# A change to a kernel

A Trainium2 kernel in Tile. Each change is traced through the code before it is run; then its result is given, and at the end why.

## The inputs

From the reference program:

~~~python
D_MODEL = 2048
BATCH = 1
SEQ = 256
DEPTH = 2
N_MIXERS = 2
N_A = (DEPTH + 1) // 2
N_B = DEPTH // 2
S5_WIDTH = D_MODEL
S5_GROUP = 16
S5_GROUPS = S5_WIDTH // S5_GROUP
S5_STATE = 64
S5_DT_MIN = 1e-3
S5_DT_MAX = 1e-1
LRU_WIDTH = ((4 * D_MODEL // 3 + 255) // 256) * 256
LRU_BLOCKS = 16
LRU_BLOCK = LRU_WIDTH // LRU_BLOCKS
LRU_C = 8.0
CONV_WIDTH = 4
FFN_HIDDEN = ((8 * D_MODEL // 3 + 255) // 256) * 256
N_MOD = 6
EPS = 1e-6
kernel_name = "adaln_hybrid_s5_rglru_swiglu"
~~~

The reference program's inputs, by name, type and shape:

~~~text
x: float32 [1, 256, 2048]
c: float32 [1, 2048]
norm_g: float32 [2, 2, 2048]
w_ada: float32 [2, 2048, 12288]
b_ada: float32 [2, 12288]
s5_w_in: float32 [1, 2048, 2048]
s5_lam_re: float32 [1, 128, 64]
s5_lam_im: float32 [1, 128, 64]
s5_log_dt: float32 [1, 128]
s5_b_re: float32 [1, 128, 64, 16]
s5_b_im: float32 [1, 128, 64, 16]
s5_c_re: float32 [1, 128, 16, 64]
s5_c_im: float32 [1, 128, 16, 64]
s5_d: float32 [1, 2048]
s5_w_glu: float32 [1, 2048, 4096]
lru_w_in: float32 [1, 2048, 5632]
lru_conv_w: float32 [1, 4, 1, 2816]
lru_conv_b: float32 [1, 2816]
lru_w_rg: float32 [1, 16, 176, 176]
lru_b_rg: float32 [1, 2816]
lru_w_ig: float32 [1, 16, 176, 176]
lru_b_ig: float32 [1, 2816]
lru_lam: float32 [1, 2816]
lru_w_out: float32 [1, 2816, 2048]
ffn_w_gu: float32 [2, 2048, 11264]
ffn_w_down: float32 [2, 5632, 2048]
final_g: float32 [2048]
~~~

## The kernel

This version passes the check below. Parts that the changes do not touch are left out, as marked.

~~~python
import math
from contextlib import ExitStack
import numpy as np
import concourse.bass as bass
import concourse.tile as tile
from concourse import mybir
from concourse._compat import with_exitstack
from concourse.masks import make_identity
F32 = mybir.dt.float32
F32R = mybir.dt.float32r
I32 = mybir.dt.int32
AF = mybir.ActivationFunctionType
ALU = mybir.AluOpType
ADD, SUB, MUL = ALU.add, ALU.subtract, ALU.mult
PSUM = bass.MemoryType.PSUM
P = 128
T = 256
MAGIC = 12582912.0
LOG2E = 1.4426950408889634
LN2_HI = 0.693359375
LN2_LO = -2.12194440e-4
TWO_PI_A = 6.28125
TWO_PI_B = 0.0019350051879882812
TWO_PI_C = 2.0 * math.pi - TWO_PI_A - TWO_PI_B
PI_LIM = 3.1415925
def bc(ap, axis, n):
    ap = ap.unsqueeze(axis)
    shape = list(ap.shape)
    shape[axis] = n
    return ap.to_broadcast(shape)
# ... lines 31 to 54 left out
class S5:
    def __init__(self, nc, const, gen, ps, lam, bcd, ident):
        self.nc, self.const, self.gen, self.ps = nc, const, gen, ps
        self.lam, self.bcd, self.ident = lam, bcd, ident
        self.work = None
        self.gt = {}
        self.bct = {}
    def load(self):
        self.lam_t = self.const.tile([P, 4, 64], F32, name="s5lam")
        self.nc.sync.dma_start(self.lam_t, self.lam)
    def load_bc(self, t):
        if t < 16:
            bct = self.gen.tile([P, 4, 4, 16], F32, tag="bct", bufs=2, name=f"bct{t}")
            self.nc.sync.dma_start(bct, self.bcd[t])
            self.bct[t] = bct
    def prep(self, w):
        nc, c = self.nc, self.const
        v, s = nc.vector, nc.scalar
        N = 64
        lr, li, ldt, self.dsk = (self.lam_t[:, i] for i in range(4))
        self.ag = c.tile([P, 2, N, 4], F32, name="s5ag")
        self.al = c.tile([P, 3, N, 5], F32, name="s5al")
        self.dec = c.tile([P, N], F32, name="s5dec")
        self.ph = c.tile([P, 2, 2, N, 8], F32, name="s5ph")
        self.gs = c.tile([P, 2, 4, 4, 32], F32, name="s5gs")
        self.ls = [c.tile([P, 2, 4, 5, 32], F32, name=f"s5ls{i}") for i in range(4)]
        self.d0 = [c.tile([P, 4, 64], F32, name=f"s5d0{i}") for i in range(2)]
        self.pT = self.ps.tile([P, 4, 4, 32], F32, tag="pt", bufs=1, name="s5pT")
# ... lines 83 to 87 left out
        def one(nm):
            return w.tile([P, N], F32, tag=nm, name=nm)
        def two(nm):
            return w.tile([P, 2, N], F32, tag=nm, name=nm)
        mm = w.tile([P, 2, N, 4], F32, name="prm")
        nn = w.tile([P, 2, N, 4], F32, name="prn")
# ... lines 94 to 97 left out
            def wide(x):
                if not k:
                    return bc(x, 1, 2)
                return bc(x, 2, k)
# ... lines 102 to 110 left out
        def normalise(a):
            m = mm[:, :, :, 0]
            v.tensor_tensor(m, a, a, MUL)
            v.tensor_tensor(m[:, 0], m[:, 0], m[:, 1], ADD)
            v.tensor_scalar(m[:, 0], m[:, 0], -0.5, 1.5, MUL, ADD)
            v.tensor_tensor(a, a, bc(m[:, 0], 1, 2), MUL)
# ... lines 117 to 195 left out
    def gen_gl(self, t):
        if t >= 16:
            return
        nc, g = self.nc, self.gen
        e = nc.gpsimd
        bct = self.bct.pop(t)
        sl = slice(4 * t, 4 * t + 4)
        B = [bct[:, i] for i in range(2)]
        C = [bct[:, 2 + i] for i in range(2)]
        m = [g.tile([P, 4, 5, 16], F32, tag=f"gm{i}", bufs=1, name=f"gm{i}_{t}") for i in range(2)]
        def prod(out, a, pw, n):
            e.tensor_tensor(out[:, :, 0:n], bc(a, 2, n), bc(pw, 3, 16), MUL)
        agr, agi = self.ag[:, 0, sl], self.ag[:, 1, sl]
        alr, ali, aln = (self.al[:, i, sl] for i in range(3))
        for (x, pr, pi, dst, n, op1, pi2, op2) in (
                (C, alr, ali, self.ls[t % 4], 5, SUB, aln, SUB),
                (B, agr, agi, self.gs, 4, SUB, agi, ADD)):
            for ri, (u, w_, op) in enumerate(((pr, pi, op1), (pi2, pr, op2))):
                prod(m[0], x[0], u, n)
                prod(m[1], x[1], w_, n)
                for h in range(2):
                    pp = slice(64 * h, 64 * h + 64)
                    e.tensor_tensor(dst[pp, ri, :, :, 16 * h:16 * h + 16], m[0][pp, :, 0:n], m[1][pp, :, 0:n], op)
    def gen_p(self, t):
        if t >= 16:
            return
        nc, g = self.nc, self.gen
        sl = slice(4 * t, 4 * t + 4)
        pt = g.tile([P, 2, 4, 8, 8], F32, tag="pt", bufs=2, name=f"pt{t}")
        lo = [bc(self.ph[:, i, 0, sl], 2, 8) for i in range(2)]
        hi = [bc(self.ph[:, i, 1, sl], 3, 8) for i in range(2)]
        for i, e in ((0, nc.gpsimd), (1, nc.vector if self.work else nc.gpsimd)):
            if e is nc.gpsimd:
                pm = [g.tile([P, 4, 8, 8], F32, tag=f"pm{j}", bufs=1, name=f"pm{i}{j}_{t}") for j in range(2)]
            else:
                pm = self.work.tile([P, 2, 4, 8, 8], F32, tag="sm", bufs=1, name=f"pm{i}_{t}")
                pm = [pm[:, 0], pm[:, 1]]
            e.tensor_tensor(pm[0], lo[0], hi[i], MUL)
            e.tensor_tensor(pm[1], lo[1], hi[1 - i], MUL)
            e.tensor_tensor(pt[:, i], pm[0], pm[1], ADD if i else SUB)
        d0 = self.d0[t % 2]
        nc.scalar.activation(d0[:, :, 1:64], bc(self.dec[:, sl], 2, 63), AF.Copy)
        self.gt.setdefault(t, {}).update(pt=pt, d0=d0)
    def gen2(self, t):
        if t >= 16:
            return []
        nc, g = self.nc, self.gen
        gs, ls, pt = self.gs, self.ls[t % 4], self.pT
        d = self.gt.setdefault(t, {})
        def tr(i):
            if i == 0:
                d["G"] = g.tile([P, 2, 4, 128], F32, tag="G", bufs=2, name=f"G{t}")
            pg = self.ps.tile([P, 4, 128], F32, tag="pg", bufs=1, name=f"pg{t}_{i}")
            for r in range(4):
                nc.tensor.transpose(pg[:, r], gs[:, i, r], self.ident)
            nc.scalar.activation(d["G"][:, i], pg, AF.Copy)
        def tt(r, i):
            for q in range(4):
                nc.tensor.matmul(pt[32 * q:32 * q + 32, r, q:4], gs[:, i, r, 3], ls[:, i, r, 0:4 - q],
                                 start=(i == 0), stop=(i == 1), tile_position=(0, 32 * q), skip_group_check=True)
        def ev():
            d["T"] = g.tile([P, 4, 4, 32], F32, tag="T", bufs=3, name=f"T{t}")
            for r in range(4):
                nc.vector.scalar_tensor_tensor(d["T"][:, r], self.ident.rearrange("p (q c) -> p q c", c=32),
                                               self.dsk[:, 4 * t + r:4 * t + r + 1], pt[:, r], MUL, ADD)
        o = [lambda: tr(0)]
        o += [lambda r=r: (tt(r, 0), tt(r, 1)) for r in range(4)]
        return o + [lambda: (ev(), tr(1))]
    def u2(self, t, u):
        nc = self.nc
        U = self.work.tile([P, 4, 64], F32, tag="U2", bufs=2, name=f"U2_{t}")
        for r in range(4):
            for q in range(4):
                nc.scalar.activation(U[32 * q:32 * q + 32, r], u[32 * r:32 * r + 32, 64 * q:64 * q + 64], AF.Copy)
        self.gt[t]["U"] = U
    def states(self, t):
# ... lines 272 to 276 left out
        G, U = d["G"], d["U"]
        st = {}
        def mm(i, rr):
            if i == 0 and rr == 0:
                st["pv"] = self.ps.tile([P, 2, 4, 64], F32, tag="pv", bufs=1, name=f"pv{t}")
            for r in (rr, rr + 1):
                nc.tensor.matmul(st["pv"][:, i, r], G[:, i, r], U[:, r], start=True, stop=True)
        def chain():
# ... lines 285 to 287 left out
            def wt(nm):
                return w.tile([P, 2, T], F32, tag=nm, bufs=1, name=f"{nm}_{t}")
# ... lines 290 to 296 left out
            S = w.tile([P, 2, 4, 64], F32, tag="S", bufs=1, name=f"S_{t}")
# ... lines 298 to 304 left out
    def outs(self, t, done):
# ... lines 306 to 310 left out
        st = {}
        def rnd(q, j):
            U, S, Tt = d["U"], d["S"], d["T"]
            if q == 0 and j == 0:
                st["py"] = self.ps.tile([P, 4, 64], F32, tag="py", bufs=1, name=f"py{t}")
            py = st["py"]
            k = 32 * (q + 1)
            for r in range(4):
# ... lines 319 to 322 left out
                else:
                    nc.tensor.matmul(py[o, q, 1:64], ls[:, j - 1, r, q + 1], S[:, j - 1, r, 0:63],
                                     start=False, stop=(j == 2), tile_position=(0, 32 * r), skip_group_check=True)
        def fin():
            del self.gt[t]
            done(t, st["py"].rearrange("p a b -> p (a b)"))
        return [lambda q=q: (rnd(q, 0), rnd(q, 1), rnd(q, 2)) for q in range(4)] + [fin]
class Stream:
    def __init__(self, nc, raw, spl, items, nraw, npiece, cond, condz, ones, raw_mod):
        self.nc, self.raw, self.spl = nc, raw, spl
        self.items, self.nraw, self.npiece = items, nraw, npiece
        self.cond, self.condz, self.ones, self.mod = cond, condz, ones, raw_mod
        self.loaded = 0
        self.done = 0
        self.tiles = {}
        self.pieces = []
        self.live = 0
        self.part = 0
        self.ps = None
        self.ew = None
        self.bank = None
    def load(self, upto):
        while self.loaded < min(upto, len(self.items)):
            kind, ap, n = self.items[self.loaded]
            t = self.raw.tile([P, 2048], F32, tag="raw", name=f"raw{self.loaded}")
            nk = n if kind == "w" else 16
            self.nc.sync.dma_start(t[:, 0:nk * P], ap)
            self.tiles[self.loaded] = t
            self.loaded += 1
    def step(self):
        nc = self.nc
        i = self.done
        self.load(i + self.nraw)
        kind, _, n = self.items[i]
        t = self.tiles[i]
        if kind != "w":
            getattr(self, "ada_" + kind)(t, n)
            self.done += 1
            return
        h = (n + 1) // 2
        a, b = ((0, h), (h, n))[self.part]
        k = b - a
        wh = self.spl.tile([P, 8, P], F32R, tag="wh", name=f"wh{i}_{a}")
        wl = self.spl.tile([P, 8, P], F32R, tag="wl", name=f"wl{i}_{a}")
        src = t[:, a * P:b * P]
        dh = wh[:, 0:k].rearrange("p k m -> p (k m)")
        nc.scalar.activation(dh, src, AF.Copy)
        nc.vector.tensor_tensor(wl[:, 0:k].rearrange("p k m -> p (k m)"), src, dh.bitcast(F32), SUB)
        for j in range(k):
            self.pieces.append((wh[:, j], wl[:, j], j == k - 1))
        self.live += 1
        self.part += 1
        if self.part == 2:
            self.part = 0
            self.done += 1
    def ada_a(self, t, n):
        self.nc.vector.tensor_tensor_reduce(t, t, self.cond, 1.0, 0.0, MUL, ADD, self.mod[:, n:n + 1])
    def ada_g(self, t, n):
        self.nc.gpsimd.tensor_tensor(t, t, self.cond, MUL)
        self.nc.scalar.activation(t, t, AF.Copy, accum_out=self.mod[:, n:n + 1])
    def ada_p(self, t, n):
        nc = self.nc
        q = n % 4
        if q == 0:
            self.bank = self.ps.tile([P, 512], F32, tag="pa", bufs=1, name=f"pa{n}")
        for c in range(4):
            nc.tensor.matmul(self.bank[32 * c:32 * c + 32], self.condz[:, 4 * q + c], t[:, 512 * c:512 * c + 512],
                             start=(q == 0), stop=(q == 3), tile_position=(0, 32 * c), skip_group_check=True)
        if q == 3:
            rows = self.ew.tile([P, 512], F32, tag="par", bufs=1, name=f"par{n}")
            nc.scalar.activation(rows, self.bank, AF.Copy)
            pc = self.ps.tile([P, 4], F32, tag="pa", bufs=1, name=f"pc{n}")
            for j in range(4):
                nc.tensor.matmul(pc[:, j:j + 1], rows[:, j * P:j * P + P], self.ones[:, 0:1], start=True, stop=True)
            nc.vector.tensor_copy(self.mod[:, n - 3:n + 1], pc)
    def upto(self, n):
        while self.done < n:
            self.step()
    def ahead(self):
        while self.done < len(self.items) and (self.live < self.npiece or self.items[self.done][0] != "w"):
            self.step()
    def next(self):
        if not self.pieces:
            self.ahead()
        self.cur = self.pieces.pop(0)
        return self.cur[0], self.cur[1]
    def used(self):
        if self.cur[2]:
            self.live -= 1
            self.ahead()
    def take(self, n):
        while len(self.pieces) < n:
            self.step()
        out, self.pieces = self.pieces[:n], self.pieces[n:]
        return out
    def free(self, n):
        self.live -= n
        self.ahead()
class Model:
    def __init__(self, ctx, tc, d, out):
        self.ctx, self.tc, self.nc, self.d, self.out = ctx, tc, tc.nc, d, out
        self.side = []
    def pump(self, n=1):
        while self.side and n:
            try:
                next(self.side[0])
                n -= 1
            except StopIteration:
                self.side.pop(0)
    def mac(self, bank, w, x, first, last):
        mm = self.nc.tensor.matmul
        wh, wl = w
        if first:
            mm(bank, wh, x, start=True, stop=False, skip_group_check=True)
            mm(bank[:, 0], wl, x[:, 0], start=False, stop=False, skip_group_check=True)
        else:
            mm(bank[:, 0], wl, x[:, 0], start=False, stop=False, skip_group_check=True)
            mm(bank, wh, x, start=False, stop=last, skip_group_check=True)
    def product(self, ps, rhs, nk, name):
        bank = ps.tile([P, 2, T], F32, tag="mm", name=name)
        for k in range(nk):
            self.mac(bank, self.st.next(), rhs(k), k == 0, k == nk - 1)
            self.st.used()
        return bank
    def product2(self, ps, rhs, names):
        banks = [ps.tile([P, 2, T], F32, tag="mm", name=n) for n in names]
        w = self.st.take(32)
        for k in range(16):
            for i in range(2):
                self.mac(banks[i], w[16 * i + k][0:2], rhs(k), k == 0, k == 15)
            if k % 8 == 7:
                self.st.free(2)
        return banks
    def halves(self, pool, bank, dst, name):
        nc = self.nc
        lo = pool.tile([P, T], F32, tag="evlo", bufs=2, name=f"lo_{name}")
        nc.scalar.activation(lo, bank[:, 1], AF.Copy)
        nc.vector.tensor_tensor(dst, bank[:, 0], lo, ADD)
    def split(self, dst, src):
        self.nc.scalar.activation(dst[:, 0], src, AF.Copy)
        self.nc.vector.tensor_tensor(dst[:, 1], src, dst[:, 0].bitcast(F32), SUB)
    def mods(self, layer, which):
        b = layer * 96 + which * 16
        m = self.mod[:, b:b + 16]
        self.nc.vector.tensor_tensor(m, self.modr[:, b:b + 16], self.bada[:, b:b + 16], ADD)
        return m
    def scale(self, layer, which):
        sc = self.mods(layer, 3 * which + 1)
        self.sh = self.mods(layer, 3 * which)
        self.gsc = self.gscs[:, layer, which]
        self.nc.vector.scalar_tensor_tensor(self.gsc, sc, 1.0, self.ng[:, 2 * layer + which], ADD, MUL)
    def sq_add(self, k):
        nc = self.nc
        if k == 0:
            nc.scalar.activation(self.acc, self.X[:, k], AF.Square)
            return
        sq = self.sqp.tile([P, T], F32, tag="sq", bufs=2, name=f"sq{k}")
        nc.scalar.activation(sq, self.X[:, k], AF.Square)
        if k < 15:
            nc.vector.tensor_tensor(self.acc, self.acc, sq, ADD)
        self.sq = sq
    def rstd(self, ps, name):
        nc = self.nc
        bank = ps.tile([P, 2, T], F32, tag="nrm", bufs=1, name=f"nrm_{name}")
        pn = bank[:, 0, 0:2]
        for h in range(2):
            nc.tensor.matmul(pn[:, h:h + 1], self.acc[:, h * P:h * P + P], self.ones[:, 0:1], start=True, stop=False)
            nc.tensor.matmul(pn[:, h:h + 1], self.sq[:, h * P:h * P + P], self.ones[:, 0:1], start=False, stop=True)
        var = self.ew.tile([P, 2], F32, tag="var", bufs=1, name=f"var_{name}")
        rs = self.ew.tile([P, 2], F32, tag="rs", bufs=1, name=f"rs_{name}")
        nc.vector.tensor_scalar(var, pn, 1.0 / 2048.0, 1e-6, MUL, ADD)
        nc.gpsimd.tensor_tensor(rs, var, self.mhalf, ALU.pow)
        dg = self.ew.tile([P, 2, P], F32, tag="dgn", bufs=1, name=f"dgn_{name}")
        bank = ps.tile([P, 2, T], F32, tag="nrm", bufs=1, name=f"nrb_{name}")
        for h in range(2):
            nc.vector.tensor_scalar(dg[:, h], self.ident, rs[:, h:h + 1], None, MUL)
            nc.tensor.matmul(bank[:, 0, h * P:h * P + P], self.ones, dg[:, h], start=True, stop=True)
        return bank[:, 0]
    def modulate(self, ps, name):
        nc = self.nc
        ts = {}
        def scaled(k):
            ts[k] = self.ew.tile([P, T], F32, tag="nt1", bufs=4, name=f"nt{name}_{k}")
            nc.scalar.activation(ts[k], self.X[:, k], AF.Copy, scale=self.gsc[:, k:k + 1])
        for k in (1, 3, 5, 7):
            scaled(k)
        rs = self.rstd(ps, name)
        rsb = self.ew.tile([P, T], F32, tag="rsb", bufs=1, name=f"rsb_{name}")
        nc.scalar.activation(rsb, rs, AF.Copy)
        def norm(k):
            if k >= 16:
                return
            if k % 2:
                nc.gpsimd.tensor_tensor(ts[k], ts[k], rsb, MUL)
            else:
                ts[k] = self.ew.tile([P, T], F32, tag="nt0", bufs=2, name=f"nt{name}_{k}")
                nc.vector.scalar_tensor_tensor(ts[k], self.X[:, k], self.gsc[:, k:k + 1], rs, MUL, MUL)
            nc.scalar.activation(self.H[:, k, 0], ts[k], AF.Identity, bias=self.sh[:, k:k + 1])
        def low(k):
            nc.vector.scalar_tensor_tensor(self.H[:, k, 1], ts[k], self.sh[:, k:k + 1],
                                           self.H[:, k, 0].bitcast(F32), ADD, SUB)
        norm(0)
        norm(1)
        norm(2)
        for k in range(0, 16, 2):
            low(k)
            norm(k + 3)
            norm(k + 4)
            low(k + 1)
            if k + 9 < 16:
                scaled(k + 9)
    def rhs_h(self, k):
        return self.H[:, k]
    def ffn(self, layer, perm, nxt):
        nc, tc = self.nc, self.tc
        with ExitStack() as c:
            hp = c.enter_context(tc.tile_pool(name=f"ffn{layer}", bufs=1))
            ps = c.enter_context(tc.tile_pool(name=f"ffnps{layer}", bufs=4, space=PSUM))
            self.ew = hp
            self.modulate(ps, f"f{layer}")
            hid = hp.tile([P, 22, 2, T], F32R, name=f"hid{layer}")
            for half in range(2):
                for j in range(22):
                    nm = f"{layer}_{half}_{j}"
                    if j == 0 and half == 0:
                        bg, bu = self.product2(ps, self.rhs_h, [f"g{nm}", f"u{nm}"])
                    else:
                        bg = self.product(ps, self.rhs_h, 16, f"g{nm}")
                        bu = self.product(ps, self.rhs_h, 16, f"u{nm}")
                    g = hp.tile([P, T], F32, tag="g", bufs=2, name=f"gs{nm}")
                    u = hp.tile([P, T], F32, tag="u", bufs=2, name=f"us{nm}")
                    self.halves(hp, bg, g, f"g{nm}")
                    nc.scalar.activation(g, g, AF.Silu)
                    self.halves(hp, bu, u, f"u{nm}")
                    nc.vector.tensor_tensor(u, g, u, MUL)
                    self.split(hid[:, j], u)
                    self.pump()
                if half == 0:
                    g2 = self.mods(layer, 5)
                elif nxt:
                    self.scale(*nxt)
                for m in range(16):
                    nm = f"{layer}_{half}_{m}"
                    bd = self.product(ps, lambda k: hid[:, k], 22, f"d{nm}")
                    x = self.X[:, m]
                    t = hp.tile([P, T], F32, tag="dt", bufs=2, name=f"dt{nm}")
                    gm = g2[:, m:m + 1]
                    nc.vector.scalar_tensor_tensor(t, bd[:, 1], gm, x, MUL, ADD)
                    if perm and half == 1:
                        nc.vector.scalar_tensor_tensor(
                            x.rearrange("p (m q) -> p q m", q=4), bd[:, 0].rearrange("p (q m) -> p q m", q=4), gm,
                            t.rearrange("p (q m) -> p q m", q=4), MUL, ADD)
                    else:
                        nc.vector.scalar_tensor_tensor(x, bd[:, 0], gm, t, MUL, ADD)
                    if half == 1:
                        self.sq_add(m)
                    self.pump()
    def s5_layer(self):
        nc, tc, d = self.nc, self.tc, self.d
        st = self.st
        Y = self.X
        with ExitStack() as c:
            const = c.enter_context(tc.tile_pool(name="s5c", bufs=1))
            gen = c.enter_context(tc.tile_pool(name="s5g", bufs=1))
            s5ps = c.enter_context(tc.tile_pool(name="s5ps", bufs=1, space=PSUM))
            s5 = S5(nc, const, gen, s5ps, d["s5lam"], d["s5bc"], self.ident)
            s5.load()
            s5.load_bc(0)
            s5.load_bc(1)
            with tc.tile_pool(name="s5prep", bufs=1) as pw, tc.tile_pool(name="nps0", bufs=1, space=PSUM) as ps:
                st.ps, st.ew = ps, pw
                prep = s5.prep(pw)
                next(prep)
                nc.vector.memset(s5.pT, 0.0)
                for i in range(32):
                    st.step()
                    if i == 3:
                        nc.sync.dma_start(self.X, d["x"])
                    next(prep, None)
                    if i == 20:
                        for _ in prep:
                            pass
                        s5.gen_gl(0)
                        s5.gen_p(0)
                        s5.load_bc(2)
                        for f in s5.gen2(0):
                            f()
                    if i == 22:
                        for k in range(16):
                            self.sq_add(k)
                self.scale(0, 0)
            with tc.tile_pool(name="s5nrm", bufs=1) as pw, tc.tile_pool(name="nps1", bufs=1, space=PSUM) as ps:
                self.ew = pw
                self.modulate(ps, "s5")
                s5.gen_gl(1)
            s5.work = c.enter_context(tc.tile_pool(name="s5w", bufs=1))
            mm = c.enter_context(tc.tile_pool(name="s5mm", bufs=2, space=PSUM))
            st.ps, st.ew = mm, s5.work
            def gelu(t, py):
                nc.scalar.activation(Y[:, t], py, AF.Gelu_apprx_tanh)
            for t in range(18):
                fill = s5.outs(t - 2, gelu) + s5.states(t - 1) + s5.gen2(t + 1)
                if t < 16:
                    bank = mm.tile([P, T], F32, tag="mm", name=f"in{t}")
                    for k in range(16):
                        wh, wl = st.next()
                        h = self.H[:, k]
                        nc.tensor.matmul(bank, wh, h[:, 0], start=(k == 0), stop=False)
                        nc.tensor.matmul(bank, wh, h[:, 1], start=False, stop=False)
                        nc.tensor.matmul(bank, wl, h[:, 0], start=False, stop=(k == 15))
                        st.used()
                        n = -(-len(fill) // (16 - k))
                        for f in fill[:n]:
                            f()
                        fill = fill[n:]
                    s5.u2(t, bank)
                    s5.gen_p(t + 1)
                    s5.gen_gl(t + 2)
                    s5.load_bc(t + 3)
                for f in fill:
                    f()
                if t == 16:
                    for k in range(15):
                        self.split(self.H[:, k], Y[:, k])
            self.split(self.H[:, 15], Y[:, 15])
        with ExitStack() as c:
            wk = c.enter_context(tc.tile_pool(name="glu", bufs=1))
            ps = c.enter_context(tc.tile_pool(name="glups", bufs=4, space=PSUM))
            nc.sync.dma_start(self.X, d["x"])
            g1 = None
            for m in range(16):
                if m == 0:
# ... lines 655 to 662 left out
                v = wk.tile([P, T], F32, tag="v", bufs=2, name=f"vv{m}")
                g = wk.tile([P, T], F32, tag="g", bufs=2, name=f"gg{m}")
# ... lines 665 to 670 left out
    def lru_prep(self, const, pw):
        nc, d, v = self.nc, self.d, self.nc.vector
        self.prm = prm = const.tile([P, 8, 22], F32, name="lrup")
        nc.sync.dma_start(prm, d["lruv"])
        self.nh = const.tile([P, 2, 22], F32, name="lrunh")
        self.hb = const.tile([P, 2, 22], F32, name="lruhb")
# ... lines 677 to 679 left out
        z, w, q, sm, a = (pw.tile([P, 22], F32, name=f"lp{i}") for i in range(5))
        v.tensor_scalar(z, lam, -1.0, None, MUL)
        v.tensor_tensor(a, lam, z, ALU.min)
        yield from exp_ops(nc, [pw.tile([P, 22], F32, name=f"lex{i}") for i in range(7)], w, a)
# ... lines 684 to 694 left out
        v.scalar_tensor_tensor(sm, z, 0.0, sm, ALU.max, ADD)
        v.tensor_scalar(self.nh[:, 0], sm, -2.0, None, MUL)
        v.tensor_scalar(self.nh[:, 1], sm, -4.0, None, MUL)
    def lru_layer(self):
        nc, tc, d = self.nc, self.tc, self.d
        v, s, e = nc.vector, nc.scalar, nc.gpsimd
        with ExitStack() as c:
            big = c.enter_context(tc.tile_pool(name="lrub", bufs=1))
            ps = c.enter_context(tc.tile_pool(name="lrups", bufs=4, space=PSUM))
            prm = self.prm
            xb = big.tile([P, 22, T], F32, name="xb")
            xr = [big.tile([P, T + 4], F32, name=f"xr{i}") for i in range(2)]
            for i in range(2):
                v.memset(xr[i][:, 0:4], 0.0)
            with tc.tile_pool(name="lrun", bufs=1) as nw:
                self.ew = nw
                self.modulate(ps, "lru")
            wk = c.enter_context(tc.tile_pool(name="lruw", bufs=1))
            offs = [0]
            for j in range(22):
                offs.append(offs[-1] + len(lru_ks(j)))
            wri = {}
            def load_ri(j):
                if j < 22:
                    n = offs[j + 1] - offs[j]
                    wri[j] = wk.tile([P, 4, 2, P], F32, tag="wri", bufs=2, name=f"wri{j}")
                    nc.sync.dma_start(wri[j][:, 0:n], d["lruri"][:, offs[j]:offs[j + 1]])
            load_ri(0)
            load_ri(1)
            R = [dict() for _ in range(22)]
            G = [dict() for _ in range(22)]
            def wt(nm, j, bufs):
                return wk.tile([P, T], F32, tag=nm, bufs=bufs, name=f"{nm}{j}")
            def r0(j):
                ks = lru_ks(j)
                w = wri.pop(j)
                R[j]["ps"] = ps.tile([P, 2, T], F32, tag="ri", bufs=2, name=f"ri{j}")
                for i in range(2):
                    for a, k in enumerate(ks):
                        nc.tensor.matmul(R[j]["ps"][:, i], w[:, a, i], xb[:, k],
                                         start=(a == 0), stop=(a == len(ks) - 1))
                load_ri(j + 2)
            def r1(j):
                r = R[j]
                for nm in ("tr", "ti", "tau", "ex"):
                    r[nm] = wt(nm, j, 4 if nm != "tr" else 2)
                for i, nm in enumerate(("tr", "ti")):
                    s.activation(r[nm], r["ps"][:, i], AF.Tanh, bias=self.hb[:, i, j:j + 1], scale=0.5)
                for i, (nm, f) in enumerate((("tau", AF.Tanh), ("ex", AF.Exp))):
                    n = self.nh[:, i, j:j + 1]
                    s.activation(r[nm], r["tr"], f, bias=n, scale=n)
            def r2(j):
                r = R[j]
                r["a"] = wt("av", j, 4)
                tau, ex, a = r["tau"], r["ex"], r["a"]
                v.tensor_scalar(ex, ex, 0.5, 0.5, MUL, ADD)
                v.scalar_tensor_tensor(r["ti"], r["ti"], 1.0, xb[:, j], ADD, MUL)
                v.scalar_tensor_tensor(a, tau, -1.0, ex, ADD, MUL)
                v.scalar_tensor_tensor(ex, a, 2.0, ex, ADD, MUL)
                v.scalar_tensor_tensor(a, tau, 1.0, ex, ADD, MUL)
            def r3(j):
                if j % 2 == 0:
                    return
                for i in (j - 1, j):
                    s.activation(R[i]["tau"], R[i]["tau"], AF.Sqrt, scale=-1.0)
                for i in (j - 1, j):
                    r = R[i]
                    e.tensor_tensor(r["ti"], r["ti"], r["ex"], MUL)
                    e.tensor_tensor(r["tau"], r["tau"], r["ti"], MUL)
            def r4(j):
                if j % 2 == 0:
                    return
                for i in (j - 1, j):
                    v.tensor_tensor_scan(xb[:, i], R[i]["a"], R[i]["tau"], 0.0, MUL, ADD)
                    R[i].clear()
            def g0(j):
                G[j]["ps"] = self.product(ps, self.rhs_h, 16, f"lg{j}")
            def g1(j):
                g = G[j]
                g["g"], g["q"] = wt("gl", j, 3), wt("gq", j, 3)
                self.halves(wk, g["ps"], g["g"], f"lg{j}")
                s.activation(g["q"], g["g"], AF.Square)
            def g2(j):
                g = G[j]
                v.tensor_scalar(g["q"], g["q"], 0.044715, 1.0, MUL, ADD)
                e.tensor_tensor(g["q"], g["q"], g["g"], MUL)
                s.activation(g["q"], g["q"], AF.Tanh, scale=0.7978845608028654)
            def g3(j):
                g = G[j]
                v.scalar_tensor_tensor(g["g"], g["q"], 1.0, g["g"], ADD, MUL)
                v.scalar_tensor_tensor(xb[:, j], g["g"], 0.5, xb[:, j], MUL, MUL)
                g.clear()
                if j < 6:
                    self.split(dst[j], xb[:, j])
            ext = big.tile([P, 6, 2, T], F32R, name="yext")
            dst = [ext[:, k] for k in range(6)] + [self.H[:, k] for k in range(16)]
            def x0(j):
                if j < 2:
                    bank = first[j]
                else:
                    bank = self.product(ps, self.rhs_h, 16, f"xb{j}")
                x = xr[j % 2]
                self.halves(wk, bank, x[:, 4:], f"xb{j}")
                s.activation(xb[:, j], x[:, 4:], AF.Identity, bias=prm[:, 4, j:j + 1], scale=prm[:, 3, j:j + 1])
                for q in range(2, -1, -1):
                    v.scalar_tensor_tensor(xb[:, j], x[:, 1 + q:1 + q + T], prm[:, q, j:j + 1], xb[:, j], MUL, ADD)
            first = self.product2(ps, self.rhs_h, ["xb0", "xb1"])
            steps = ((x0, 0), (g0, 22), (r0, 3), (r4, 6), (r3, 5), (r2, 4), (r1, 3), (g3, 24), (g2, 23), (g1, 22))
            for it in range(46):
                for f, lag in steps:
                    if 0 <= it - lag < 22:
                        f(it - lag)
            for k in range(6, 22):
                self.split(dst[k], xb[:, k])
            g1v = self.mods(1, 2)
            for m in range(16):
                if m == 14:
                    self.scale(1, 1)
                bd = self.product(ps, lambda k: dst[k], 22, f"wo{m}")
                x = self.X[:, m]
                t = wk.tile([P, T], F32, tag="dt", bufs=2, name=f"dto{m}")
# ... lines 816 to 819 left out
    def run(self):
        nc, tc, ctx, d = self.nc, self.tc, self.ctx, self.d
        const = ctx.enter_context(tc.tile_pool(name="const", bufs=1))
        main = ctx.enter_context(tc.tile_pool(name="main", bufs=1))
        raw = ctx.enter_context(tc.tile_pool(name="raw", bufs=NRAW))
        spl = ctx.enter_context(tc.tile_pool(name="spl", bufs=NPIECE))
        self.ident = const.tile([P, P], F32, name="ident")
        make_identity(nc, self.ident)
        self.ones = const.tile([P, P], F32, name="ones")
        nc.vector.memset(self.ones, 1.0)
        self.mhalf = const.tile([P, 2], F32, name="mhalf")
        nc.vector.memset(self.mhalf, -0.5)
        condz = const.tile([P, 16, 32], F32, name="condz")
        nc.vector.memset(condz, 0.0)
        condt = const.tile([P, 16], F32, name="condt")
        nc.sync.dma_start(condt, d["ct"])
        nc.scalar.activation(condz[:, :, 0], condt, AF.Silu)
        self.bada = const.tile([P, 192], F32, name="bada")
        self.ng = const.tile([P, 5, 16], F32, name="ng")
        self.modr = const.tile([P, 192], F32, name="modr")
        self.mod = const.tile([P, 192], F32, name="mod")
        self.gscs = const.tile([P, 2, 2, 16], F32, name="gscs")
        self.acc = const.tile([P, T], F32, name="acc")
        self.sqp = const
        cond = main.tile([P, 2048], F32, name="cond")
        self.X = main.tile([P, 16, T], F32, name="X")
        self.H = main.tile([P, 16, 2, T], F32R, name="H")
        kinds = {}
        def ada(a, b, kind="a"):
            o = []
            for n in range(a, b):
                k = kind[(n - a) % len(kind)]
                kinds[n] = k
                o.append((k, d["wada"][n], n))
            return o
        def mix(w, a, num, den=1, lead=0):
            o, a = [], list(a)
            acc = 0
            for i, x in enumerate(w):
                o.append(x)
                acc += num if i >= lead else 0
                while a and acc >= den:
                    o.append(a.pop(0))
                    acc -= den
            return o + a
        win = [("w", d["s5win"][m], 16) for m in range(16)]
        wglu = [("w", d["s5glu"][m], 16) for m in range(32)]
        gu = [[[("w", d[f"gu{l}"][h, m], 16) for m in range(44)] for h in range(2)] for l in range(2)]
        dn = [[[("w", d[f"dn{l}"][h, m], 11) for m in range(32)] for h in range(2)] for l in range(2)]
        lin = [("w", d["lruin"][m], 16) for m in range(44)]
        lout = [("w", d["lruout"][m], 11) for m in range(32)]
        items = ada(0, 32, PLAN[0]) + mix(win, ada(32, 56, PLAN[1]), 3, 2) + mix(wglu, ada(56, 80, PLAN[2]), 1)
        items += mix(gu[0][0], ada(80, 96), 1, 2)
        items += mix(dn[0][0], ada(96, 112), 1, 2) + mix(gu[0][1], ada(112, 144), 4, 5) + dn[0][1]
        items += mix(lin[:22], ada(144, 144), 1, 2) + mix(lin[22:] + lout, ada(144, 176, PLAN[3]), 2, 3)
        items += mix(gu[1][0], ada(176, 192), 1, 2)
        items += dn[1][0] + gu[1][1] + dn[1][1]
        assert all(KINDS[n] == k for n, k in kinds.items())
        self.st = Stream(nc, raw, spl, items, NRAW, NPIECE, cond, condz, self.ones, self.modr)
        self.st.load(NRAW)
        nc.sync.dma_start(self.ng, d["gains"])
        nc.sync.dma_start(self.bada, d["bada"])
        nc.sync.dma_start(cond, d["c"].to_broadcast([P, 2048]))
        nc.scalar.activation(cond, cond, AF.Silu)
        self.s5_layer()
        with ExitStack() as c:
            lp = c.enter_context(tc.tile_pool(name="lrup", bufs=1))
            self.side.append(self.lru_prep(lp, lp))
            self.ffn(0, True, (1, 0))
            self.lru_layer()
        self.ffn(1, False, None)
        with ExitStack() as c:
            self.ew = c.enter_context(tc.tile_pool(name="fin", bufs=1))
            ps = c.enter_context(tc.tile_pool(name="finps", bufs=1, space=PSUM))
            rs = self.rstd(ps, "fin")
            for k in range(16):
                o = self.ew.tile([P, T], F32, tag="o", bufs=4, name=f"o{k}")
                nc.vector.scalar_tensor_tensor(o, self.X[:, k], self.ng[:, 4, k:k + 1], rs, MUL, MUL)
                nc.sync.dma_start(self.out[k], o)
NRAW = 4
NPIECE = 4
PLAN = ("p", "ppppaaaa", "a", "g")
def kinds_of():
    o = []
    for a, b, kind in ((0, 32, PLAN[0]), (32, 56, PLAN[1]), (56, 80, PLAN[2]), (80, 144, "a"), (144, 176, PLAN[3]),
                       (176, 192, "a")):
        o += [kind[(n - a) % len(kind)] for n in range(a, b)]
    return o
KINDS = kinds_of()
def lru_ks(j):
    b0, b1 = (128 * j) // 176, (128 * j + 127) // 176
    return list(range((176 * b0) // 128, (176 * (b1 + 1) - 1) // 128 + 1))
@with_exitstack
def trunk(ctx, tc, d, out):
    with tc.manual_schedule():
        Model(ctx, tc, d, out).run()
def lay_out(i):
    def blocks(w, nk):
        K, M = w.shape
        return w.reshape(K // (P * nk), nk, P, M // P, P).transpose(3, 0, 2, 1, 4).reshape(-1, P, nk * P)
    def pair(w, nk):
        b = blocks(w, nk)
        h = b.shape[0] // 2
        return np.stack([b[:h], b[h:]], 1).reshape(b.shape)
    def cols(a):
        a = a.reshape(a.shape[:-1] + (a.shape[-1] // P, P))
        return np.moveaxis(a, -1, 0)
# ... lines 927 to 930 left out
    w = i["w_ada"].transpose(0, 2, 1).reshape(192, P, 2048)
    o["wada"] = np.empty_like(w)
    for n, k in enumerate(KINDS):
        if k != "p":
            o["wada"][n] = w[n]
        elif n % 4 == 0:
            q = i["w_ada"][n // 96][:, n % 96 * P:n % 96 * P + 512]
            o["wada"][n:n + 4] = q.reshape(4, 4, P, 512).transpose(0, 2, 1, 3).reshape(4, P, 2048)
    o["bada"] = cols(i["b_ada"]).reshape(P, 192)
    o["gains"] = cols(np.concatenate([i["norm_g"].reshape(4, 2048), i["final_g"][None]], 0))
    o["s5win"] = blocks(i["s5_w_in"][0], 16)
    o["s5glu"] = pair(i["s5_w_glu"][0], 16)
    def states(a):
        return a.reshape(64, 2, 64).transpose(1, 2, 0).reshape(P, 64)
    ldt = np.broadcast_to(i["s5_log_dt"][0][:, None], (P, 64))
    dsk = np.broadcast_to(i["s5_d"][0].reshape(64, 1, 32), (64, 4, 32)).transpose(1, 2, 0).reshape(P, 64)
    o["s5lam"] = np.stack([states(i["s5_lam_re"][0]), states(i["s5_lam_im"][0]), states(ldt), dsk], 1)
    def group(a):
        return a.reshape(16, 4, 2, 64, 16).transpose(0, 2, 3, 1, 4).reshape(16, P, 4, 16)
# ... lines 950 to 971 left out
def kernel(**inputs):
# ... lines 973 to 976 left out
    for name, a in lay_out({k: np.asarray(v) for k, v in inputs.items()}).items():
        arrays[f"in_{name}"] = a
        d[name] = nc.dram_tensor(f"in_{name}", a.shape, mybir.dt.from_np(a.dtype), kind="ExternalInput").ap()
    out = nc.dram_tensor("out_0_dram", (16, P, T), F32, kind="ExternalOutput").ap()
# ... lines 981 to 986 left out
~~~

## The check

Each version is built for the chip and then run in the instruction-level simulator with its race detector on. The run must end, and the outputs must be finite and agree with the reference within bounds. A version can fail by a data race, a semaphore race, a deadlock, NaN or inf, wrong values, a read of memory that it has not written, or a refusal by the build. The simulator fills memory that was never written with NaN and refuses most reads of bytes that still belong to an earlier tile. Tile gives a tile its slot at its first write; tiles of one tag take their slots in the order in which the code first writes them, while other ready work may be reordered; a deadlock over slots is found when the kernel is built.

## Change 1, to the kernel above

~~~diff
--- before.py
+++ after.py
@@ -207,15 +207,19 @@
             e.tensor_tensor(out[:, :, 0:n], bc(a, 2, n), bc(pw, 3, 16), MUL)
         agr, agi = self.ag[:, 0, sl], self.ag[:, 1, sl]
         alr, ali, aln = (self.al[:, i, sl] for i in range(3))
+        for ri in range(2):
+            for h in range(2):
+                pp = slice(64 * h, 64 * h + 64)
+                nc.scalar.activation(self.gs[pp, ri, :, 3, 16 * h:16 * h + 16], B[ri][pp], AF.Copy)
         for (x, pr, pi, dst, n, op1, pi2, op2) in (
                 (C, alr, ali, self.ls[t % 4], 5, SUB, aln, SUB),
-                (B, agr, agi, self.gs, 4, SUB, agi, ADD)):
+                (B, agr[:, :, 0:3], agi[:, :, 0:3], self.gs, 3, SUB, agi[:, :, 0:3], ADD)):
             for ri, (u, w_, op) in enumerate(((pr, pi, op1), (pi2, pr, op2))):
                 prod(m[0], x[0], u, n)
                 prod(m[1], x[1], w_, n)
                 for h in range(2):
                     pp = slice(64 * h, 64 * h + 64)
-                    e.tensor_tensor(dst[pp, ri, :, :, 16 * h:16 * h + 16], m[0][pp, :, 0:n], m[1][pp, :, 0:n], op)
+                    e.tensor_tensor(dst[pp, ri, :, 0:n, 16 * h:16 * h + 16], m[0][pp, :, 0:n], m[1][pp, :, 0:n], op)
     def gen_p(self, t):
         if t >= 16:
             return
@@ -341,6 +345,7 @@
         self.ps = None
         self.ew = None
         self.bank = None
+        self.rows = None
     def load(self, upto):
         while self.loaded < min(upto, len(self.items)):
             kind, ap, n = self.items[self.loaded]
@@ -377,9 +382,6 @@
             self.done += 1
     def ada_a(self, t, n):
         self.nc.vector.tensor_tensor_reduce(t, t, self.cond, 1.0, 0.0, MUL, ADD, self.mod[:, n:n + 1])
-    def ada_g(self, t, n):
-        self.nc.gpsimd.tensor_tensor(t, t, self.cond, MUL)
-        self.nc.scalar.activation(t, t, AF.Copy, accum_out=self.mod[:, n:n + 1])
     def ada_p(self, t, n):
         nc = self.nc
         q = n % 4
@@ -388,19 +390,35 @@
         for c in range(4):
             nc.tensor.matmul(self.bank[32 * c:32 * c + 32], self.condz[:, 4 * q + c], t[:, 512 * c:512 * c + 512],
                              start=(q == 0), stop=(q == 3), tile_position=(0, 32 * c), skip_group_check=True)
+        if q == 1:
+            self.rows_out()
         if q == 3:
             rows = self.ew.tile([P, 512], F32, tag="par", bufs=1, name=f"par{n}")
             nc.scalar.activation(rows, self.bank, AF.Copy)
-            pc = self.ps.tile([P, 4], F32, tag="pa", bufs=1, name=f"pc{n}")
+            self.rows = (rows, n)
+    ada_q = ada_p
+    def rows_out(self):
+        if self.rows:
+            nc, (rows, n) = self.nc, self.rows
+            pc = self.ps.tile([P, 4], F32, tag="pc", bufs=1, name=f"pc{n}")
             for j in range(4):
                 nc.tensor.matmul(pc[:, j:j + 1], rows[:, j * P:j * P + P], self.ones[:, 0:1], start=True, stop=True)
             nc.vector.tensor_copy(self.mod[:, n - 3:n + 1], pc)
+            self.rows = None
+    def fill(self, n):
+        while n and self.done < len(self.items) and self.items[self.done][0] == "q":
+            self.step()
+            n -= 1
     def upto(self, n):
         while self.done < n:
             self.step()
-    def ahead(self):
-        while self.done < len(self.items) and (self.live < self.npiece or self.items[self.done][0] != "w"):
+    def ahead(self, n=1000):
+        while n and self.done < len(self.items):
+            kind = self.items[self.done][0]
+            if kind == "q" or kind == "w" and self.live >= self.npiece:
+                return
             self.step()
+            n -= 1
     def next(self):
         if not self.pieces:
             self.ahead()
@@ -481,33 +499,39 @@
         if k < 15:
             nc.vector.tensor_tensor(self.acc, self.acc, sq, ADD)
         self.sq = sq
-    def rstd(self, ps, name):
-        nc = self.nc
-        bank = ps.tile([P, 2, T], F32, tag="nrm", bufs=1, name=f"nrm_{name}")
-        pn = bank[:, 0, 0:2]
-        for h in range(2):
-            nc.tensor.matmul(pn[:, h:h + 1], self.acc[:, h * P:h * P + P], self.ones[:, 0:1], start=True, stop=False)
-            nc.tensor.matmul(pn[:, h:h + 1], self.sq[:, h * P:h * P + P], self.ones[:, 0:1], start=False, stop=True)
+    def norm_stat(self, ps, name):
+        nc, st = self.nc, self.st
         var = self.ew.tile([P, 2], F32, tag="var", bufs=1, name=f"var_{name}")
         rs = self.ew.tile([P, 2], F32, tag="rs", bufs=1, name=f"rs_{name}")
-        nc.vector.tensor_scalar(var, pn, 1.0 / 2048.0, 1e-6, MUL, ADD)
+        banks = [ps.tile([P, 2, T], F32, tag="nrm", bufs=2, name=f"nrm{h}_{name}") for h in range(2)]
+        for h in range(2):
+            nc.tensor.matmul(banks[h][:, 0, 0:1], self.acc[:, h * P:h * P + P], self.ones[:, 0:1],
+                             start=True, stop=False)
+        st.ps, st.ew = ps, self.ew
+        st.fill(2)
+        for h in range(2):
+            nc.tensor.matmul(banks[h][:, 0, 0:1], self.sq[:, h * P:h * P + P], self.ones[:, 0:1],
+                             start=False, stop=True)
+            nc.vector.tensor_scalar(var[:, h:h + 1], banks[h][:, 0, 0:1], 1.0 / 2048.0, 1e-6, MUL, ADD)
         nc.gpsimd.tensor_tensor(rs, var, self.mhalf, ALU.pow)
+        st.fill(2)
+        st.ahead(1)
         dg = self.ew.tile([P, 2, P], F32, tag="dgn", bufs=1, name=f"dgn_{name}")
-        bank = ps.tile([P, 2, T], F32, tag="nrm", bufs=1, name=f"nrb_{name}")
+        bank = ps.tile([P, 2, T], F32, tag="nrm", bufs=2, name=f"nrb_{name}")
         for h in range(2):
             nc.vector.tensor_scalar(dg[:, h], self.ident, rs[:, h:h + 1], None, MUL)
             nc.tensor.matmul(bank[:, 0, h * P:h * P + P], self.ones, dg[:, h], start=True, stop=True)
+        st.ahead(1)
         return bank[:, 0]
-    def modulate(self, ps, name):
-        nc = self.nc
+    def norm_apply(self, rs, name):
+        nc, st = self.nc, self.st
         ts = {}
         def scaled(k):
             ts[k] = self.ew.tile([P, T], F32, tag="nt1", bufs=4, name=f"nt{name}_{k}")
             nc.scalar.activation(ts[k], self.X[:, k], AF.Copy, scale=self.gsc[:, k:k + 1])
-        for k in (1, 3, 5, 7):
+        rsb = self.ew.tile([P, T], F32, tag="rsb", bufs=1, name=f"rsb_{name}")
+        for k in (1, 3, 5):
             scaled(k)
-        rs = self.rstd(ps, name)
-        rsb = self.ew.tile([P, T], F32, tag="rsb", bufs=1, name=f"rsb_{name}")
         nc.scalar.activation(rsb, rs, AF.Copy)
         def norm(k):
             if k >= 16:
@@ -524,6 +548,7 @@
         norm(0)
         norm(1)
         norm(2)
+        scaled(7)
         for k in range(0, 16, 2):
             low(k)
             norm(k + 3)
@@ -531,6 +556,10 @@
             low(k + 1)
             if k + 9 < 16:
                 scaled(k + 9)
+            if k == 2:
+                st.rows_out()
+    def modulate(self, ps, name):
+        self.norm_apply(self.norm_stat(ps, name), name)
     def rhs_h(self, k):
         return self.H[:, k]
     def ffn(self, layer, perm, nxt):
@@ -599,7 +628,7 @@
                     if i == 3:
                         nc.sync.dma_start(self.X, d["x"])
                     next(prep, None)
-                    if i == 20:
+                    if i == 18:
                         for _ in prep:
                             pass
                         s5.gen_gl(0)
@@ -607,14 +636,19 @@
                         s5.load_bc(2)
                         for f in s5.gen2(0):
                             f()
+                        s5.gen_gl(1)
+                    if i == 26:
+                        nc.sync.dma_start(self.cond, d["c"].to_broadcast([P, 2048]))
+                        nc.scalar.activation(self.cond, self.cond, AF.Silu)
                     if i == 22:
                         for k in range(16):
                             self.sq_add(k)
+                st.rows_out()
                 self.scale(0, 0)
             with tc.tile_pool(name="s5nrm", bufs=1) as pw, tc.tile_pool(name="nps1", bufs=1, space=PSUM) as ps:
                 self.ew = pw
                 self.modulate(ps, "s5")
-                s5.gen_gl(1)
+            st.rows_out()
             s5.work = c.enter_context(tc.tile_pool(name="s5w", bufs=1))
             mm = c.enter_context(tc.tile_pool(name="s5mm", bufs=2, space=PSUM))
             st.ps, st.ew = mm, s5.work
@@ -645,6 +679,7 @@
                     for k in range(15):
                         self.split(self.H[:, k], Y[:, k])
             self.split(self.H[:, 15], Y[:, 15])
+            st.rows_out()
         with ExitStack() as c:
             wk = c.enter_context(tc.tile_pool(name="glu", bufs=1))
             ps = c.enter_context(tc.tile_pool(name="glups", bufs=4, space=PSUM))
@@ -706,9 +741,10 @@
             xr = [big.tile([P, T + 4], F32, name=f"xr{i}") for i in range(2)]
             for i in range(2):
                 v.memset(xr[i][:, 0:4], 0.0)
-            with tc.tile_pool(name="lrun", bufs=1) as nw:
+            with tc.tile_pool(name="lrun", bufs=1) as nw, tc.tile_pool(name="lrunps", bufs=1, space=PSUM) as nps:
                 self.ew = nw
-                self.modulate(ps, "lru")
+                self.modulate(nps, "lru")
+            rps = c.enter_context(tc.tile_pool(name="lrurps", bufs=2, space=PSUM))
             wk = c.enter_context(tc.tile_pool(name="lruw", bufs=1))
             offs = [0]
             for j in range(22):
@@ -728,7 +764,7 @@
             def r0(j):
                 ks = lru_ks(j)
                 w = wri.pop(j)
-                R[j]["ps"] = ps.tile([P, 2, T], F32, tag="ri", bufs=2, name=f"ri{j}")
+                R[j]["ps"] = rps.tile([P, 2, T], F32, tag="ri", bufs=2, name=f"ri{j}")
                 for i in range(2):
                     for a, k in enumerate(ks):
                         nc.tensor.matmul(R[j]["ps"][:, i], w[:, a, i], xb[:, k],
@@ -804,7 +840,10 @@
                 for f, lag in steps:
                     if 0 <= it - lag < 22:
                         f(it - lag)
-            for k in range(6, 22):
+                if it == 44:
+                    for k in range(6, 14):
+                        self.split(dst[k], xb[:, k])
+            for k in range(14, 22):
                 self.split(dst[k], xb[:, k])
             g1v = self.mods(1, 2)
             for m in range(16):
@@ -844,14 +883,8 @@
         cond = main.tile([P, 2048], F32, name="cond")
         self.X = main.tile([P, 16, T], F32, name="X")
         self.H = main.tile([P, 16, 2, T], F32R, name="H")
-        kinds = {}
-        def ada(a, b, kind="a"):
-            o = []
-            for n in range(a, b):
-                k = kind[(n - a) % len(kind)]
-                kinds[n] = k
-                o.append((k, d["wada"][n], n))
-            return o
+        def ada(a, b):
+            return [(KINDS[n], d["wada"][n], n) for n in range(a, b)]
         def mix(w, a, num, den=1, lead=0):
             o, a = [], list(a)
             acc = 0
@@ -868,19 +901,19 @@
         dn = [[[("w", d[f"dn{l}"][h, m], 11) for m in range(32)] for h in range(2)] for l in range(2)]
         lin = [("w", d["lruin"][m], 16) for m in range(44)]
         lout = [("w", d["lruout"][m], 11) for m in range(32)]
-        items = ada(0, 32, PLAN[0]) + mix(win, ada(32, 56, PLAN[1]), 3, 2) + mix(wglu, ada(56, 80, PLAN[2]), 1)
-        items += mix(gu[0][0], ada(80, 96), 1, 2)
-        items += mix(dn[0][0], ada(96, 112), 1, 2) + mix(gu[0][1], ada(112, 144), 4, 5) + dn[0][1]
-        items += mix(lin[:22], ada(144, 144), 1, 2) + mix(lin[22:] + lout, ada(144, 176, PLAN[3]), 2, 3)
-        items += mix(gu[1][0], ada(176, 192), 1, 2)
+        items = ada(0, 32) + mix(win, ada(32, 60), 7, 4)
+        items += mix(wglu, ada(60, 80), 2, 3) + gu[0][0][:1] + ada(80, 84) + mix(gu[0][0][1:], ada(84, 96), 1, 2)
+        items += mix(dn[0][0], ada(96, 106), 1, 3) + mix(gu[0][1], ada(106, 130), 11, 20)
+        items += mix(dn[0][1], ada(130, 140), 1, 3)
+        items += lin[:1] + ada(140, 144) + lin[1:22] + mix(lin[22:] + lout, ada(144, 176), 2, 3)
+        items += gu[1][0][:1] + ada(176, 180) + mix(gu[1][0][1:], ada(180, 192), 1, 2)
         items += dn[1][0] + gu[1][1] + dn[1][1]
-        assert all(KINDS[n] == k for n, k in kinds.items())
+        assert sorted(x[2] for x in items if x[0] != "w") == list(range(192))
         self.st = Stream(nc, raw, spl, items, NRAW, NPIECE, cond, condz, self.ones, self.modr)
         self.st.load(NRAW)
         nc.sync.dma_start(self.ng, d["gains"])
         nc.sync.dma_start(self.bada, d["bada"])
-        nc.sync.dma_start(cond, d["c"].to_broadcast([P, 2048]))
-        nc.scalar.activation(cond, cond, AF.Silu)
+        self.cond = cond
         self.s5_layer()
         with ExitStack() as c:
             lp = c.enter_context(tc.tile_pool(name="lrup", bufs=1))
@@ -891,21 +924,14 @@
         with ExitStack() as c:
             self.ew = c.enter_context(tc.tile_pool(name="fin", bufs=1))
             ps = c.enter_context(tc.tile_pool(name="finps", bufs=1, space=PSUM))
-            rs = self.rstd(ps, "fin")
+            rs = self.norm_stat(ps, "fin")
             for k in range(16):
                 o = self.ew.tile([P, T], F32, tag="o", bufs=4, name=f"o{k}")
                 nc.vector.scalar_tensor_tensor(o, self.X[:, k], self.ng[:, 4, k:k + 1], rs, MUL, MUL)
                 nc.sync.dma_start(self.out[k], o)
 NRAW = 4
 NPIECE = 4
-PLAN = ("p", "ppppaaaa", "a", "g")
-def kinds_of():
-    o = []
-    for a, b, kind in ((0, 32, PLAN[0]), (32, 56, PLAN[1]), (56, 80, PLAN[2]), (80, 144, "a"), (144, 176, PLAN[3]),
-                       (176, 192, "a")):
-        o += [kind[(n - a) % len(kind)] for n in range(a, b)]
-    return o
-KINDS = kinds_of()
+KINDS = "p" * 32 + "ppppaaaappppaaaappppaaaapppp" + "a" * 20 + "q" * 4 + "a" * 56 + "q" * 4 + "a" * 32 + "q" * 4 + "a" * 12
 def lru_ks(j):
     b0, b1 = (128 * j) // 176, (128 * j + 127) // 176
     return list(range((176 * b0) // 128, (176 * (b1 + 1) - 1) // 128 + 1))
@@ -931,7 +957,7 @@
     w = i["w_ada"].transpose(0, 2, 1).reshape(192, P, 2048)
     o["wada"] = np.empty_like(w)
     for n, k in enumerate(KINDS):
-        if k != "p":
+        if k == "a":
             o["wada"][n] = w[n]
         elif n % 4 == 0:
             q = i["w_ada"][n // 96][:, n % 96 * P:n % 96 * P + 512]
~~~

### Trace

1. The hunks, in order.
 - `gen_gl`: ScalarE copies B into `gs[..., 3, ...]`; GpSimd now computes only indices 0 to 2.
 - Stream: `ada_g` goes, `rows`, `rows_out`, `ada_q`, `fill` and `ahead(n)` come; `pc` becomes a PSUM tag of its own.
 - `norm_stat` and `norm_apply`: two `nrm` banks, stream steps inside the norm, `scaled(7)` later, `rows_out` at k == 2.
 - `s5_layer`: prep drained at i == 18, `gen_gl(1)` earlier, `cond` loaded at i == 26, flushes added.
 - `lru_layer`: PSUM pools `lrunps` and `lrurps`, early splits at it == 44.
 - `run`, `KINDS`, `lay_out`: new item order and the kind "q".

2. `gen_gl` shapes. `gs` is [P,2,4,4,32], so the new output is [64,4,16], and `B[ri][pp]` from `bct[:, ri]` is [64,4,16]. `agr[:, :, 0:3]` is [P,4,3], `bc` makes [P,4,3,16], and `m[..][:, :, 0:n]` matches with n = 3; C keeps n = 5 and writes all five indices of `ls`. Index 3 of `gs` is written in all four (ri, h) blocks by ScalarE, indices 0 to 2 by GpSimd, so the change leaves nothing unwritten that was written before. The operands are SBUF fp32, legal for ScalarE.

3. Is the value right? The copy equals the old product only if `ag[..., 3]` is 1 + 0i. `tt` pairs `gs[:, i, r, 3]` with `ls[0:4-q]`, which fits index 3 being the zeroth power, with any discretisation gain carried by `al`. The lines of `prep` that fill `ag` are left out, so this stays an open risk; nothing printed contradicts it.

4. `gs` order. `gen_gl(1)` now follows `for f in s5.gen2(0): f()`, so `gen2(0)` has issued its reads of `gs` before the overwrite; Tile tracks the WAR. `gen_gl(1)` pops `bct1`, loaded at the start. `load_bc(2)` takes the slot of `bct0`, already consumed by `gen_gl(0)`. Its `ls[1]` is untouched until `gen2(1)` at t = 0. Closed.

5. `KINDS` length: 32+28+20+4+56+4+32+4+12 = 192. The q groups are 80-83, 140-143 and 176-179, each starting at a multiple of 4, and `lay_out` repacks every kind but "a". `ada_q = ada_p` uses n % 4 correctly. All p groups in 32-59 start at 32, 40, 48, 56. `sorted(...)` covers 0 to 191 once.

6. Could a `p` run outside a pool? The mix 7/4 pops 1,2,2,2 per four weights, 28 after 16, so 58 and 59 come right after `win[15]`. `ahead()` passes `p` and `a` items at once, so they run by t = 15 with `st.ps = mm`. The rows of 59 are flushed by `st.rows_out()` before that ExitStack ends. Rows of 31 are flushed before `self.scale(0, 0)`. Rows of 35 leave at n = 41, before `par` is rewritten at 43.

7. `nps1`: stream position 32 is `win[0]`; two `ahead(1)` calls make its two halves, live 2. No p, no `rows`. The later `rows_out` after the pool closes finds None.

8. Do the q items line up? `ahead` stops at "q", so a stream stuck there would later pop an empty list. At FFN 0 entry `gu[0][0][:1]` has been split into 2 parts and the next item is 80. `fill(2)` does 80, 81; the next does 82, 83; two `ahead(1)` calls split the next weight, live 4. `take(32)` then finds exactly 32 pieces. LRU: `lin[0]`, 140-143, `lin[1]`, the same. FFN 1: the same with 176-179. `fin`: `done == len(items)` ends both loops.

9. PSUM banks. s5ps holds pt, pg, pv, py = 4 as printed. Prep adds pa and pc: 6. nps1 adds 2: 6. Main loop adds mm 2, pa, pc: 8. FFN: mm 4, nrm 2, pa, pc: 8. LRU norm: mm 4 plus nrm 2, pa, pc: 8; afterwards mm 4 and ri 2. A PSUM tag in the left-out lines of `chain` or `outs` would overflow; none is seen.

10. `nrm`. Each h has its own bank, with `start=True, stop=False` then the closing matmul; `pa` writes between them land in another bank. The Trainium skill says `first_mm` clears only its own bank's bits on the quadrants written, so the open sums survive. The third `nrm` tile takes the slot of `banks[0]` after its `var` read. Closed without a cycle.

11. `norm_apply`: scaled 1, 3, 5, then 7 before the loop; 9 comes after low(1), so four `nt1` slots hold. norm(7) runs at k = 4, after scaled(7).

12. Are modulation columns written before `mods` reads them?
 - mods(0,5), 80-95: q flushed at k == 2 of the norm, 84-95 popped within 24 weights of 43.
 - scale(1,0), 96-127: 127 is pop 22 of 11/20, after 40 of 44 weights.
 - mods(1,2), 128-143: 139 in `dn[0][1]`, 140-143 in the LRU norm.
 - scale(1,1), 144-175: pop 32 after weight 48, that is 26 lout items; m == 14 follows 28.
 - mods(1,5), 176-191: like FFN 0.
 - scale(0,1), 48-79: 79 is pop 20, after the 30th glu weight. The call sits in left-out lines of `s5_layer`. Were it at m == 14, prefetch of 4 halves has already split items 28 and 29 and popped 79; an earlier call would read unwritten `modr`. Not decidable from print.

13. `cond` is first needed by `ada_a` for n = 36, after prep; its load is at i == 26. `self.cond` is set before `s5_layer`. `ada_p` uses only `condz`.

14. LRU splits at it == 44: `dst[6..13]` is `H[:, 0..7]`. The last `g0` is it 43, so every read of `H` is issued. `xb[13]` finished in g3 at it 37. Closed by the lag table.

15. FFN space, summed over the tiles: shared pools 131,976 bytes, lrup about 2,112, ffn 63,504 including `par` 2,048, about 197.6 KB against about 212,800 usable. Room remains.

16. Weighing. The printed lines close the slots, banks, stream positions and mod order. What remains is the value of `ag[..., 3]` and the place of scale(0,1), both unseen, with numbers that fit the change. The riskiest new access is the q stepping inside the norm, closed by the two `fill(2)` calls, which step each whole q group there. The forecast is a pass.

Verdict before the run: it passes the check (chance of passing: 77 in 100).

### Result

The version passed the check.

## Why change 1 passed

A near version read memory that it had not written, or went out of bounds:

~~~text
RuntimeError: Attempt to read data for sbuf tensor modr_85 (id: 13) accessed memory that's partially uninitialized
~~~

From that version to this one:

~~~diff
--- before.py
+++ after.py
@@ -680,4 +680,5 @@
                         self.split(self.H[:, k], Y[:, k])
             self.split(self.H[:, 15], Y[:, 15])
+            st.rows_out()
         with ExitStack() as c:
             wk = c.enter_context(tc.tile_pool(name="glu", bufs=1))
@@ -957,5 +958,5 @@
     o["wada"] = np.empty_like(w)
     for n, k in enumerate(KINDS):
-        if k != "p":
+        if k == "a":
             o["wada"][n] = w[n]
         elif n % 4 == 0:
~~~

The easiest place to break is the delayed flush. `ada_p` no longer writes `modr` at q == 3. It only sets `self.rows`, and the columns arrive when `rows_out` runs: at the next `q == 1` or at an explicit call.

The groups at 32, 40 and 48 are flushed at 41, 49 and 57. The group 56-59 is the last "p" group, and the next `q == 1` is item 81, inside FFN 0's `norm_stat`. The added `st.rows_out()` after `self.split(self.H[:, 15], Y[:, 15])` writes columns 56-59 while `mm` and `s5.work` are still open.

The near version lacks that line, and its message names `modr` as "partially uninitialized". The likely reader is the `mods` call for columns 48-63 in `scale(0, 1)`: 12 of its 16 columns written, 56-59 not. That call stands in left-out lines, but FFN 0's `norm_apply` uses its `gsc` and `sh`, and `ffn` makes no call to `scale` before its `modulate`; so the call comes before `modulate`, and item 81, which runs inside that `modulate`, flushes too late for its read.

The rule comes from the code and the message: a delayed write needs a flush before its reader. The near version's `if k != "p":` also lays "q" blocks out as "a" blocks, which would give wrong values; not run past the read error. This version has `if k == "a":`. The simulator pass settles nothing about the chip.

The trace in hindsight. Step 6 decided it: "The rows of 59 are flushed by `st.rows_out()` before that ExitStack ends", the line whose absence the near run punishes. It did not say which reader needs columns 56-59, and step 12 followed only column 79 for scale(0,1).

The 192 kinds, 28 pops over 16 weights, eight banks, pops 20, 22 and 32, and 131,976 plus 2,112 plus 63,504 bytes all hold.

Steps 3, 9 and 12 rested on left-out lines. The pass supports that `ag[..., 3]` is one within the bounds, that no hidden PSUM tag overflows, and that scale(0,1) comes late enough.

To carry over. When a change delays a write to the next trip of a stream, list each last group before a gap in that kind of item and find the explicit flush that stands before the first reader of its columns.
